# A change to a kernel

A Trainium2 kernel in raw Bass. Each change is traced through the code before it is run; then its result is given, and at the end why.

## The inputs

From the reference program:

~~~python
D_MODEL = 1024
BATCH = 1
SEQ = 2048
DEPTH = 1
EPS = 1e-6
NEG_INF = -1e30
ATTN_HEADS = 8
ATTN_KV_HEADS = 2
ATTN_HEAD_DIM = 64
ATTN_WIDTH = ATTN_HEADS * ATTN_HEAD_DIM
ATTN_KV_WIDTH = ATTN_KV_HEADS * ATTN_HEAD_DIM
WINDOW = 128
BLOCK = 128
NUM_BUCKETS = 32
MAX_DISTANCE = 128
GLA_HEADS = 4
GLA_KEY_DIM = 64
GLA_VALUE_DIM = 128
GLA_KEY_WIDTH = GLA_HEADS * GLA_KEY_DIM
GLA_WIDTH = GLA_HEADS * GLA_VALUE_DIM
GLA_GATE_RANK = 16
GLA_GATE_NORMALIZER = 16.0
GLA_CHUNK = 64
MIX_WIDTH = ATTN_WIDTH + GLA_WIDTH
SPLIT_SIZES = (ATTN_WIDTH, ATTN_KV_WIDTH, ATTN_KV_WIDTH, ATTN_WIDTH,
               GLA_KEY_WIDTH, GLA_KEY_WIDTH, GLA_WIDTH, GLA_WIDTH, GLA_GATE_RANK)
N_IN = sum(SPLIT_SIZES)
kernel_name = "hybrid_swa_sink_gla_parallel_heads"
_drawn_inputs = setup_inputs
def setup_inputs(seed: int = 0) -> dict:
    key = jax.random.key(seed)
    ks = jax.random.split(key, 11)
    nrm = jax.random.normal
    return {
        "x": nrm(ks[0], (BATCH, SEQ, D_MODEL), jnp.float32),
        "norm_gain": 1.0 + 0.01 * nrm(ks[1], (DEPTH, D_MODEL), jnp.float32),
        "w_in": nrm(ks[2], (DEPTH, D_MODEL, N_IN), jnp.float32) * D_MODEL ** -0.5,
        "w_gate_up": nrm(ks[3], (DEPTH, GLA_GATE_RANK, GLA_KEY_WIDTH), jnp.float32) * GLA_GATE_RANK ** -0.5,
        "b_gate": 0.1 * nrm(ks[4], (DEPTH, GLA_KEY_WIDTH), jnp.float32),
        "rel_bias": 0.1 * nrm(ks[5], (NUM_BUCKETS, ATTN_HEADS), jnp.float32),
        "sinks": 0.5 * nrm(ks[6], (DEPTH, ATTN_HEADS), jnp.float32),
        "gla_norm_gain": 1.0 + 0.01 * nrm(ks[7], (DEPTH, GLA_VALUE_DIM), jnp.float32),
        "w_out": nrm(ks[8], (DEPTH, MIX_WIDTH, D_MODEL), jnp.float32) * MIX_WIDTH ** -0.5,
        "final_norm_gain": 1.0 + 0.01 * nrm(ks[9], (D_MODEL,), jnp.float32),
    }
def setup_inputs(seed=0):
    import zlib
    import numpy as np
    out = dict(_drawn_inputs(seed))
    spreads = {}
    factors = {'norm_gain': 6.528,
     'b_gate': 3.321,
     'rel_bias': 8.0,
     'sinks': 8.0,
     'gla_norm_gain': 8.0,
     'final_norm_gain': 5.703}
    for name, (base, spread) in spreads.items():
        noise = np.random.default_rng([zlib.crc32(name.encode()), seed]).standard_normal(out[name].shape)
        drawn = base * np.exp(spread * noise) if base else spread * noise
        out[name] = __import__('jax').numpy.asarray(drawn.astype(out[name].dtype))
    for name, factor in factors.items():
        out[name] = (out[name] * factor).astype(out[name].dtype)
    return out
~~~

## The kernel

This version passes the check below. Parts that the changes do not touch are left out, as marked.

~~~python
from contextlib import ExitStack
import numpy as np
import concourse.bass as bass
from concourse import mybir
F32 = mybir.dt.float32
F32R = mybir.dt.float32r
BF16 = mybir.dt.bfloat16
ALU = mybir.AluOpType
ACT = mybir.ActivationFunctionType
P = 128
D = 1024
S = 2048
T = S // P
KT = D // P
# ... lines 15 to 20 left out
GH, GK, GV, GR, GC = 4, 64, 128, 16, 64
# ... lines 22 to 29 left out
N_IN = C_R + GR
HALF = KT // 2
NW = 512
G_ZA, G_ZG, G_KV, G_Q, G_QK, G_V, G_OUT0, G_OUT1 = range(8)
# ... lines 34 to 51 left out
def a_filled(t, k):
    return 9 * t + (k - 3)
def a_bank(k):
# ... lines 55 to 66 stand in the diff
    if isinstance(t, int) and t == T:
        return 4 * t - 4 + g
    return 4 * t + (g - 2)
def acc_prior(t, g):
    if isinstance(t, int) and t == 0:
        return 0
    if isinstance(t, int) and t == T:
        return 2 * t + (g - 4) // 2
    return 2 * t + (g // 2 - 1)
def is_t(t, n):
    return isinstance(t, int) and t == n
def steps(eng, body):
    body(0, 0)
    body(1, 1)
    with eng.Fori(2, T - 2, 2) as t:
# ... lines 82 to 85 left out
def hybrid_block(nc, x, norm_gain, w_in, w_gate_up, b_gate, rel_bias, sinks, gla_norm_gain, w_out,
                 final_norm_gain, out):
    x_t = x.rearrange("o (t p) d -> (o t) p d", p=P)
    out_t = out.rearrange("o (t p) d -> (o t) p d", p=P)
# ... lines 90 to 95 stand in the diff
            return ctx.enter_context(nc.sbuf_tensor(name, shape, dt))
        def bank(name):
            return ctx.enter_context(nc.psum_tensor(name, [P, 512], F32))
        def sem(name):
            return ctx.enter_context(nc.semaphore(name))
        w_block = [sb(f"w_block{i}", [P, 2, KT, NW], F32R) for i in range(3)]
        xb = sb("xb", [P, 2, D])
        ht = sb("ht", [P, 2, 2, KT, P], F32R)
# ... lines 104 to 106 left out
        stage_r = sb("stage_r", [P, KT, GR])
        ident = sb("ident", [P, P])
# ... lines 109 to 115 left out
        w_r = sb("w_r", [P, KT, 2 * GR], F32R)
        r_t = sb("r_t", [2 * GR + 1, P])
        w_up = sb("w_up", [2 * GR + 1, GKW])
# ... lines 119 to 128 left out
        x_loaded = [sem(f"x_loaded{i}") for i in range(2)]
# ... lines 130 to 145 left out
        ss_ready = sem("ss_ready")
        ms_ready = sem("ms_ready")
# ... lines 148 to 153 stand in the diff
            eng.sem_inc(held, 1)
        def square_x(act, n, slot, loads):
            act.wait_ge(x_loaded[slot], loads)
            nc.scalar.activation(junk[:], xb[:, slot, :], ACT.Square,
                                 accum_out=ss[:, slot:slot + 1]).then_inc(ss_ready, 1)
        def rstd_x(pool, n, slot):
            pool.wait_ge(ss_ready, n + 1)
            hold(pool)
            nc.gpsimd.tensor_scalar(ms[:, slot:slot + 1], ss[:, slot:slot + 1], 1.0 / D, EPS,
                                    ALU.mult, ALU.add).then_inc(ms_ready, 1)
            pool.wait_ge(ms_ready, n + 1)
            nc.gpsimd.tensor_tensor(rstd[:, slot:slot + 1], ms[:, slot:slot + 1], half[:, 0:1],
                                    ALU.pow).then_inc(rstd_ready, 1)
        def scale_x(dve, n, slot):
            dve.wait_ge(rstd_ready, n + 1)
            nc.vector.tensor_scalar(xb[:, slot, :], xb[:, slot, :], rstd[:, slot:slot + 1], None,
                                    ALU.mult).then_inc(h_ready, 1)
        def raw_pair(g, i):
            if g == G_OUT1:
                return raw_out[:, i % 2]
            return raw_w[:, i]
        def load_raw(sp, g, i):
            c0, n = G_COLS[g]
            if g == G_OUT1:
# ... lines 178 to 201 left out
        def split_hi(act, g, kts):
            for kt in kts:
                raw, dst, gain = split_views(g, kt)
                if g >= G_QK and kt == 0:
                    act.wait_ge(acc_filled, 4 * T - (3, 2, 0, 0)[g - G_QK])
                if g == G_OUT1 and kt == 0:
                    act.wait_ge(w_lo, split_count(G_OUT0, KT - 1))
                if g == G_OUT1:
                    act.wait_ge(raw_out_loaded[(kt // 2) % 2], 32 * (kt // 4 + 1))
                else:
                    act.wait_ge(raw_loaded[kt // 2], 32 * (g + 1))
                nc.scalar.activation(dst[:, 0], raw, ACT.Copy, scale=gain).then_inc(w_hi, 1)
        def split_lo(dve, g, kts):
            for kt in kts:
                raw, dst, gain = split_views(g, kt)
                dve.wait_ge(w_hi, split_count(g, kt))
                nc.vector.scalar_tensor_tensor(out=dst[:, 1], in0=raw, scalar=gain, in1=dst[:, 0].bitcast(F32),
                                               op0=ALU.mult, op1=ALU.subtract).then_inc(w_lo, 1)
        def split_r_hi():
            nc.scalar.wait_ge(raw_r_loaded, 16)
            for kt in range(KT):
                nc.scalar.activation(w_r[:, kt, 0:GR], stage_r[:, kt, :], ACT.Copy,
                                     scale=gain_col[:, kt:kt + 1]).then_inc(w_r_hi, 1)
        def split_r_lo():
            for kt in range(KT):
                nc.vector.wait_ge(w_r_hi, kt + 1)
# ... lines 228 to 233 stand in the diff
        oa = bank("oa")
        with ExitStack() as pa:
# ... lines 236 to 252 left out
            acc_filled = sem("acc_filled")
            acc_drained = [sem(f"acc_drained{i}") for i in range(2)]
            tp_filled = sem("tp_filled")
# ... lines 256 to 276 left out
            def a_data(eng, t, k):
                eng.wait_ge(tp_drained[a_bank(k)], a_prior(t, k) + 1)
        with ExitStack() as pb:
# ... lines 280 to 284 left out
            mix_t = sbb("mix_t", [P, 2, KT, P], F32R)
# ... lines 286 to 310 left out
            rb = tp[2]
# ... lines 312 to 317 left out
            b_acc_filled = sem("b_acc_filled")
            b_acc_drained = [sem(f"b_acc_drained{i}") for i in range(2)]
            b_tp_filled = sem("b_tp_filled")
            b_tp_drained = [sem(f"b_tp_drained{i}") for i in range(2)]
            r_filled = sem("r_filled")
            rt_copied = sem("rt_copied")
# ... lines 324 to 344 left out
            mix_hi = sem("mix_hi")
# ... lines 346 to 356 left out
            def b_data(eng, t, k):
                eng.wait_ge(b_tp_drained[k % 2], b_prior(t, k) + 1)
# ... lines 359 to 361 left out
        with nc.Block() as block:
            @block.sync
            def _(sp):
                sp.dma_start(xb[:, 0, :], x_t[0]).then_inc(x_loaded[0], 16)
# ... lines 366 to 369 left out
                sp.dma_start(xb[:, 1, :], x_t[1]).then_inc(x_loaded[1], 16)
# ... lines 371 to 375 left out
                sp.dma_start(w_up[0:GR, :], w_gate_up[0]).then_inc(const_loaded, 16)
                sp.dma_start(w_up[GR:2 * GR, :], w_gate_up[0]).then_inc(const_loaded, 16)
                sp.dma_start(w_up[2 * GR:, :], b_gate).then_inc(const_loaded, 16)
                for g in (G_ZG, G_KV, G_Q):
# ... lines 380 to 388 left out
                sp.wait_ge(tp_filled, 2)
                sp.dma_start(xb[:, 0, :], x_t[2]).then_inc(x_loaded[0], 16)
                sp.dma_start(stage_r[:], w_in_k[:, :, C_R:N_IN]).then_inc(raw_r_loaded, 16)
# ... lines 392 to 397 stand in the diff
                    if not (isinstance(t, int) and t == 0):
# ... lines 399 to 407 stand in the diff
                    step(t, 0, t + 3)
# ... lines 409 to 416 left out
                for i in range(2):
                    load_raw(sp, G_OUT1, i)
# ... lines 419 to 421 left out
                sp.dma_start(yb[:, 0, :], x_t[0]).then_inc(y_loaded[0], 16)
                sp.dma_start(gain_row[:], final_norm_gain.partition_broadcast(P))\
                  .then_inc(gain_loaded_b, 16)
                sp.wait_ge(mixa_stored, 16 * T)
# ... lines 426 to 431 stand in the diff
                        sp.dma_start(out_t[t - 2], yb[:, p, :]).then_inc(out_stored[p], 16)
                    if is_t(t, T):
                        return
                    if not is_t(t, 0):
                        settle(sp)
                        sp.wait_ge(b_tp_filled, b_filled(t, 1))
                        sp.dma_start(mix[:], mix_dram[t]).then_inc(mix_loaded, 16)
                        if not is_t(t, 1):
# ... lines 440 to 457 stand in the diff
                sp.dma_start(out_t[T - 1], yb[:, (T - 1) % 2, :]).then_inc(out_stored[(T - 1) % 2], 16)
# ... lines 459 to 461 left out
            def _(pool):
                nc.gpsimd.memset(half[:], -0.5).then_inc(const_set, 1)
                nc.gpsimd.memset(ident[:], 0.0).then_inc(ident_set, 1)
                pool.wait_ge(ident_set, 1)
                nc.gpsimd.affine_select(out=ident[:], in_=ident[:], compare_op=ALU.not_equal,
                                        fill=1.0, base=0, pattern=[[-1, P]],
                                        channel_multiplier=1).then_inc(ident_set, 1)
                nc.gpsimd.memset(r_t[:], 1.0).then_inc(const_set, 1)
# ... lines 470 to 473 left out
                rstd_x(pool, 0, 0)
# ... lines 475 to 484 left out
                def step(t, p):
                    first = isinstance(t, int) and t == 0
                    tail = isinstance(t, int) and t == T
                    if not tail:
                        rstd_x(pool, t + 1, 1 - p)
# ... lines 490 to 492 left out
                        if not (isinstance(t, int) and t < 2):
# ... lines 494 to 504 left out
                    if not tail:
                        pool.wait_ge(rec_ready, 4 * t + 4)
                        pool.wait_ge(acc_drained[1], 2 * t + 1)
                        if not (isinstance(t, int) and t < 2):
# ... lines 509 to 519 left out
                def step(t, p):
                    if not is_t(t, 0):
                        pool.wait_ge(at_copied, t)
                        hold(pool)
                        nc.gpsimd.affine_select(
                            out=a_t[:], in_=a_t[:], compare_op=ALU.is_ge, fill=0.0, base=0,
# ... lines 526 to 533 stand in the diff
                        nc.gpsimd.tensor_scalar(ms4[:], ss4[:], 1.0 / GV, EPS, ALU.mult, ALU.add)\
                            .then_inc(ms4_ready, 1)
# ... lines 536 to 554 left out
            def _(act):
                nc.scalar.preload_act_table_set("natural_log_exp_and_others")
# ... lines 557 to 562 stand in the diff
                                         ACT.Copy).then_inc(h_hi, 1)
                split_hi(act, G_ZA, range(2))
                for j in range(2):
                    act.wait_ge(tp_filled, j + 1)
                    nc.scalar.activation(ht[:, 0, 0, HALF * j:HALF * j + HALF, :],
                                         tp[j][:, :].rearrange("p (k c) -> p k c", c=P),
                                         ACT.Copy).then_inc(h_hi, 1)
                split_hi(act, G_ZA, range(2, KT))
                split_hi(act, G_ZG, range(KT))
                def step(t, p):
                    first = isinstance(t, int) and t == 0
                    second = isinstance(t, int) and t == 1
                    tail = isinstance(t, int) and t == T
                    cols = P if second else 2 * P
                    if not tail:
                        square_x(act, t + 1, 1 - p, 8 * t + (16 if p == 0 else 24))
                    if not first:
                        act.wait_ge(tp_filled, a_filled(t, 0))
                        nc.scalar.activation(q2t[:, 0:4, :], tp[a_bank(0)][:, :].rearrange(
                            "p (h c) -> p h c", c=P), ACT.Copy).then_inc(tp_drained[a_bank(0)], 1)
                    def exp_z(j):
                        act.wait_ge(acc_filled, 4 * t + (j + 1))
# ... lines 585 to 588 left out
                        nc.scalar.activation(ez[:, 2 + j, :], acc[j][:, :], ACT.Copy)\
# ... lines 590 to 596 left out
                    def probs_t_out(j):
                        act.wait_ge(tp_filled, a_filled(t, 2 + j))
                        b = a_bank(2 + j)
                        src = tp[b][:, :].rearrange("p (h s c) -> p h s c", h=2, s=2)
                        nc.scalar.activation(probs_t[:, 2 * j:2 * j + 2, 0:cols // P, :], src[:, :, 0:cols // P, :],
                                             ACT.Copy).then_inc(tp_drained[b], 1)
                    last = isinstance(t, int) and t == T - 1
                    if not tail:
                        exp_z(0)
                    if first:
                        split_hi(act, G_KV, range(KT))
                    if last:
                        split_hi(act, G_QK, range(2))
                    if tail:
                        split_hi(act, G_V, range(4, 8))
                    if not first:
                        exps(0)
                    if last:
                        split_hi(act, G_QK, range(2, 4))
# ... lines 616 to 622 left out
                    if first:
                        split_hi(act, G_Q, range(KT))
                    if not first:
                        probs_t_out(2)
                    if last:
                        split_hi(act, G_QK, range(4, 8))
                    if not tail:
                        h_part_hi(t, 0, 1 - p)
                        h_part_hi(t, 1, 1 - p)
                        act.wait_ge(tp_filled, a_filled(t, 8))
                        nc.scalar.activation(k2t[:, :, p, :, :], tp[a_bank(8)][:, :].rearrange(
                            "p (s h c) -> p s h c", s=2, h=AKV), ACT.Copy)\
                            .then_inc(tp_drained[a_bank(8)], 1)
                        act.wait_ge(acc_filled, 4 * t + 4)
                        if not first:
                            act.wait_ge(tp_filled, a_filled(t, 1))
                        nc.scalar.activation(q2[:, :, 0:AD], acc[1][:, :].rearrange(
                            "p (h d) -> p h d", d=AD), ACT.Copy, scale=AD ** -0.5).then_inc(q_hi, 1)
                    if is_t(t, T - 2):
                        split_r_hi()
                    if last:
                        split_hi(act, G_V, range(4))
                steps(act, step)
                pass_a_done(act)
                def hi_part(t, k, dst, counter):
                    act.wait_ge(b_tp_filled, b_filled(t, k))
                    nc.scalar.activation(dst, tp[k % 2][:, :].rearrange("p (k c) -> p k c", c=P),
                                         ACT.Copy).then_inc(counter, 1)
                def square_y(t, p):
# ... lines 652 to 671 stand in the diff
                            "p (j c) -> p j c", c=P), ACT.Copy)
# ... lines 673 to 679 stand in the diff
                                             scale=GK ** -0.5)
                        nc.scalar.activation(qk[:, GKW:], acc[0][:, GKW:], ACT.Copy)\
                            .then_inc(b_acc_drained[0], 1)
                        act.wait_ge(r_filled, 2 * t + 2)
                        if not first:
                            act.wait_ge(ls_ready, t)
                        y = rb[:, 256:512]
                        nc.scalar.activation(l_b[:], y, ACT.Abs).then_inc(l_ready, 1)
                        act.wait_ge(l_ready, 3 * t + 1)
# ... lines 689 to 695 stand in the diff
                        nc.scalar.activation(fexp[:], fsum[:], ACT.Exp, scale=1.0 / GATE_NORM)\
                            .then_inc(fexp_ready, 1)
                    if not first:
                        act.wait_ge(o_filled, t)
                        if not is_t(t, 1):
# ... lines 701 to 704 left out
                    if not tail:
# ... lines 706 to 708 left out
                        nc.scalar.activation(e_dn[:], bb, ACT.Exp, scale=-1.0 / GATE_NORM)\
# ... lines 710 to 724 stand in the diff
                square_y(T + 1, 1)
            @block.vector
            def _(dve):
                nc.vector.memset(line, NEG).then_inc(line_set, 1)
                nc.vector.memset(zline, 0.0).then_inc(line_set, 1)
                scale_x(dve, 0, 0)
                dve.wait_ge(ident_set, 2)
                nc.vector.tensor_copy(ident_r[:], ident[:]).then_inc(ident_set, 1)
                split_lo(dve, G_ZA, range(2))
                for j in range(2):
                    dve.wait_ge(h_hi, j + 1)
                    nc.vector.tensor_tensor(ht[:, 0, 1, HALF * j:HALF * j + HALF, :],
                                            tp[j][:, :].rearrange("p (k c) -> p k c", c=P),
                                            ht[:, 0, 0, HALF * j:HALF * j + HALF, :].bitcast(F32),
                                            ALU.subtract).then_inc(tp_drained[j], 1)
                split_lo(dve, G_ZA, range(2, KT))
                split_lo(dve, G_ZG, range(KT))
                def step(t, p):
                    first = isinstance(t, int) and t == 0
                    second = isinstance(t, int) and t == 1
                    tail = isinstance(t, int) and t == T
# ... lines 746 to 761 left out
                    def recip(j, c):
                        dve.wait_ge(e1_ready, 2 * t + (j + 1))
                        nc.vector.reciprocal(ez[:, j, 256 * c:256 * c + 256],
                                             ez[:, j, 256 * c:256 * c + 256]).then_inc(rec_ready, 1)
                    def probs_t_out(j):
                        dve.wait_ge(tp_filled, a_filled(t, 2 + j))
                        b = a_bank(2 + j)
                        src = tp[b][:, :].rearrange("p (h s c) -> p h s c", h=2, s=2)
                        nc.vector.tensor_copy(probs_t[:, 2 * j:2 * j + 2, 0:cols // P, :],
                                              src[:, :, 0:cols // P, :]).then_inc(tp_drained[b], 1)
                    if not tail:
                        scale_x(dve, t + 1, 1 - p)
                    last_tile = isinstance(t, int) and t == T - 1
                    if first:
                        split_lo(dve, G_KV, range(KT))
                        split_lo(dve, G_Q, range(KT))
                    if not first:
                        dve.wait_ge(tp_filled, a_filled(t, 1))
                        nc.vector.tensor_copy(q2t[:, 4:8, :], tp[a_bank(1)][:, :].rearrange(
                            "p (h c) -> p h c", c=P)).then_inc(tp_drained[a_bank(1)], 1)
                        if tail:
                            split_lo(dve, G_V, range(4, 6))
# ... lines 784 to 786 left out
                    if last_tile:
                        split_lo(dve, G_QK, range(2))
                    if tail:
                        split_lo(dve, G_V, range(6, 8))
                    if not (first or tail):
                        recip(0, 0)
# ... lines 793 to 796 left out
                    if last_tile:
                        split_lo(dve, G_QK, range(2, 4))
                    if not (first or tail):
                        recip(0, 1)
# ... lines 801 to 808 left out
                    if last_tile:
                        split_lo(dve, G_QK, range(4, 8))
                    if not tail:
                        if not first:
                            recip(1, 0)
                        dve.wait_ge(acc_filled, 4 * t + 3)
                        if not first:
                            dve.wait_ge(tp_filled, a_filled(t, 0))
# ... lines 817 to 835 left out
                    if not tail:
                        for k in range(2):
                            dve.wait_ge(h_hi, 2 * t + (3 + k))
                            nc.vector.tensor_tensor(
                                ht[:, 1 - p, 1, HALF * k:HALF * k + HALF, :],
                                tp[a_bank(6 + k)][:, :].rearrange("p (k c) -> p k c", c=P),
                                ht[:, 1 - p, 0, HALF * k:HALF * k + HALF, :].bitcast(F32),
                                ALU.subtract).then_inc(tp_drained[a_bank(6 + k)], 1)
# ... lines 844 to 857 stand in the diff
                        split_lo(dve, G_V, range(4))
# ... lines 859 to 861 left out
                def lo_part(t, k, dst, hi, counter, count):
                    dve.wait_ge(counter, count)
                    nc.vector.tensor_tensor(dst, tp[k % 2][:, :].rearrange("p (k c) -> p k c", c=P),
                                            hi.bitcast(F32), ALU.subtract).then_inc(b_tp_drained[k % 2], 1)
                def finish(t, p):
                    if is_t(t, 2):
                        dve.wait_ge(gain_loaded_b, 16)
                    dve.wait_ge(rsy_ready, t - 1)
                    nc.vector.scalar_tensor_tensor(out=yb[:, p, :], in0=yb[:, p, :], scalar=rsy[:, p:p + 1],
                                                   in1=gain_row[:], op0=ALU.mult, op1=ALU.mult)\
# ... lines 872 to 879 stand in the diff
                        dve.wait_ge(u_filled, t)
                        dve.wait_ge(state_ready, 2 * t)
# ... lines 882 to 889 stand in the diff
                                                       in1=l_b[:], op0=ALU.min, op1=ALU.subtract)\
# ... lines 891 to 901 left out
                            .then_inc(fsum_ready, 1)
# ... lines 903 to 909 stand in the diff
                        dve.wait_ge(fexp_ready, t + 1)
                        if not first:
                            dve.wait_ge(x_state, t)
# ... lines 913 to 918 stand in the diff
                            last = nc.vector.tensor_tensor(mix_g[:, o], o_b[o], mix_g[:, o], ALU.mult)
                        last.then_inc(mix_ready, 1)
                        lo_part(t, 1, mix_t[:, 1, HALF:KT, :], mix_t[:, 0, HALF:KT, :], mix_hi, 2 * t)
                    if not tail:
                        dve.wait_ge(decay_ready, t + 1)
                        dve.wait_ge(b_tp_filled, b_filled(t, 2))
                        nc.vector.tensor_tensor(q_dec[:], tp[0][:, 0:2 * P].rearrange(
# ... lines 926 to 936 stand in the diff
                        for g in range(2):
                            dve.wait_ge(b_acc_filled, acc_use(t, 2 + g) + 1)
# ... lines 939 to 946 left out
            def _(pe):
                def h_transposes(t, k, slot, xslot):
                    b = a_bank(6 + k)
                    for c in range(4):
                        kt = HALF * k + c
                        last = nc.tensor.transpose(tp[b][:, c * P:(c + 1) * P],
                                                   xb[:, xslot, kt * P:(kt + 1) * P], ident[:])
                    last.then_inc(tp_filled, 1)
                def project_b(b, g, p, kts, unsplit):
                    for kt in kts:
                        if unsplit:
                            pe.wait_ge(w_lo, split_count(g, kt))
                        for i, (a, w) in enumerate(((0, 0), (0, 1), (1, 0))):
                            last = nc.tensor.matmul(acc[b][:, :], ht[:, p, a, kt, :],
                                                    w_home[g][:, w, kt, :],
                                                    start=(kt == 0 and i == 0), stop=(kt == KT - 1 and i == 2))
                    if KT - 1 in kts:
                        last.then_inc(b_acc_filled, 1)
                def project_r(p):
                    for kt in range(KT):
                        for s in range(2):
                            last = nc.tensor.matmul(rb[0:2 * GR, 0:P], w_r[:, kt, :], ht[:, p, s, kt, :],
                                                    start=(kt == 0 and s == 0), stop=(kt == KT - 1 and s == 1))
                    last.then_inc(r_filled, 1)
                pe.wait_ge(ident_set, 2)
                pe.wait_ge(h_ready, 1)
                for j in range(2):
                    for c in range(4):
                        kt = HALF * j + c
                        last = nc.tensor.transpose(tp[j][:, c * P:(c + 1) * P],
                                                   xb[:, 0, kt * P:(kt + 1) * P], ident[:])
                    last.then_inc(tp_filled, 1)
                def step(t, p):
                    first = isinstance(t, int) and t == 0
                    second = isinstance(t, int) and t == 1
                    tail = isinstance(t, int) and t == T
                    def project(g, halves):
                        b, n = g % 2, G_COLS[g][1]
                        if 0 in halves and not (first and g < 2):
                            pe.wait_ge(acc_drained[b], 2 * t + g // 2)
                        for half_ in halves:
                            for kt in range(HALF * half_, HALF * half_ + HALF):
                                if first:
                                    pe.wait_ge(w_lo, split_count(g, kt))
                                hi, lo = ht[:, p, 0, kt, :], ht[:, p, 1, kt, :]
                                for i, (a, w) in enumerate(((hi, 0), (hi, 1), (lo, 0))):
                                    last = nc.tensor.matmul(acc[b][:, 0:n], a, w_home[g][:, w, kt, :],
                                                            start=(kt == 0 and i == 0),
                                                            stop=(kt == KT - 1 and i == 2))
                        if 1 in halves:
                            last.then_inc(acc_filled, 1)
                    def q_transposes(k):
# ... lines 999 to 1004 left out
                        last.then_inc(tp_filled, 1)
# ... lines 1006 to 1021 left out
                    def probs_transposes(j):
# ... lines 1023 to 1029 left out
                        last.then_inc(tp_filled, 1)
                    def attend(h0):
# ... lines 1032 to 1035 left out
                        for h in range(h0, h0 + 4):
                            if h % 2 == 0:
                                a_data(pe, t, 2 + h // 2)
# ... lines 1039 to 1045 left out
                    if tail:
                        for k in range(2):
                            a_data(pe, t - 1, 6 + k)
# ... lines 1049 to 1071 left out
                    else:
                        for k in range(2):
                            a_data(pe, t - 1, 6 + k)
                    project(G_ZA, (0,))
# ... lines 1076 to 1078 left out
                    project(G_ZA, (1,))
                    if not first:
                        scores(0)
                    project(G_ZG, (0,))
                    if not first:
                        scores(4)
                    project(G_ZG, (1,))
# ... lines 1086 to 1088 left out
                    project(G_KV, (0,))
# ... lines 1090 to 1093 left out
                    project(G_KV, (1,))
                    if not first:
                        attend(4)
                    pe.wait_ge(h_ready, t + 2)
# ... lines 1098 to 1104 stand in the diff
                        for h in range(AKV):
                            last = nc.tensor.matmul(
                                tp[a_bank(8)][:, (2 * s + h) * P:(2 * s + h + 1) * P],
# ... lines 1108 to 1118 stand in the diff
                    def output(g, kts):
                        if 0 in kts:
                            acc_free(2 + g)
                        for kt in kts:
                            if second:
                                pe.wait_ge(w_lo, split_count(G_OUT0 + g, kt))
                            for i, (a, w) in enumerate(((0, 0), (0, 1), (1, 0))):
                                last = nc.tensor.matmul(acc[g][:, :], mix_t[:, a, kt, :],
# ... lines 1127 to 1129 left out
                        if KT - 1 in kts:
                            last.then_inc(b_acc_filled, 1)
                    def mix_transposes():
                        tp_free(0)
                        pe.wait_ge(mix_loaded, 16 * t)
                        for c in range(HALF):
                            last = nc.tensor.transpose(tp[0][:, c * P:(c + 1) * P],
# ... lines 1137 to 1143 stand in the diff
                        for b in range(3):
# ... lines 1145 to 1155 stand in the diff
                            pe.wait_ge(x_state, t - 1)
                            pe.wait_ge(at_copied, t - 1)
# ... lines 1158 to 1164 left out
                    if not (first or tail):
# ... lines 1166 to 1172 stand in the diff
                            rows = slice(GK * (h % 2), GK * (h % 2) + GK)
# ... lines 1174 to 1180 left out
                    if not tail:
                        pe.wait_ge(rt_copied, t + 1)
                        for j in range(2):
                            last = nc.tensor.matmul(rb[:, 256 + j * P:256 + (j + 1) * P],
                                                    w_up[:, j * P:(j + 1) * P], r_t[:],
# ... lines 1186 to 1193 stand in the diff
                        pe.wait_ge(state_ready, 2 * t)
# ... lines 1195 to 1204 left out
                        else:
                            mix_transposes()
# ... lines 1207 to 1209 left out
                    if not first:
                        tp_free(1)
                        pe.wait_ge(mix_ready, t)
                        for c in range(HALF):
                            last = nc.tensor.transpose(tp[1][:, c * P:(c + 1) * P],
                                                       mix[:, AW + c * P:AW + (c + 1) * P], ident[:])
                        last.then_inc(b_tp_filled, 1)
                    if not tail:
                        tp_free(2)
                        acc_data(pe, t, 0)
                        for c in range(4):
                            last = nc.tensor.transpose(tp[0][:, c * P:(c + 1) * P],
                                                       qk[:, c * P:(c + 1) * P], ident[:])
                        last.then_inc(b_tp_filled, 1)
# ... lines 1224 to 1246 stand in the diff
                        last.then_inc(b_tp_filled, 1)
# ... lines 1248 to 1252 left out
def kernel(**inputs):
# ... lines 1254 to 1259 left out
    for name in _INS:
        a = _np.ascontiguousarray(inputs[name])
        arrays[f"in_{name}_dram"] = a
        args.append(nc.dram_tensor(f"in_{name}_dram", a.shape, _mybir.dt.from_np(a.dtype),
                                   kind="ExternalInput").ap())
    args.append(nc.dram_tensor("out_0_dram", (1, S, D), F32, kind="ExternalOutput").ap())
# ... lines 1266 to 1268 left out
~~~

## The check

Each version is built for the chip and then run in the instruction-level simulator with its race detector on. The run must end, and the outputs must be finite and agree with the reference within bounds. A version can fail by a data race, a semaphore race, a deadlock, NaN or inf, wrong values, a read of memory that it has not written, or a refusal by the build. The simulator fills memory that was never written with NaN and refuses most reads of bytes that still belong to an earlier tile.

## Change 1, to the kernel above

~~~diff
--- before.py
+++ after.py
@@ -55,12 +55,10 @@
     return (k + 2) % 3
 def a_prior(t, k):
     return 3 * t + (k - 4) // 3
-def b_short(t, k):
-    return isinstance(t, int) and (t == T or (t == T - 1 and k == 5))
 def b_filled(t, k):
-    return 6 * t + (k - (3 if b_short(t, k) else 1))
+    return 4 * t + (k - 1)
 def b_prior(t, k):
-    return 3 * t + (k // 2 - (2 if b_short(t, k) else 1))
+    return 2 * t + (k // 2 - 1)
 def acc_use(t, g):
     if isinstance(t, int) and t == 0:
         return g
@@ -90,6 +88,7 @@
     w_in_k = w_in.rearrange("l (k p) n -> (l p) k n", p=P)
     w_out_k = w_out.rearrange("l (k p) n -> (l p) k n", p=P)
     mix_dram = nc.dram_tensor("mix_scratch", (T, P, D), F32).ap()
+    ht_dram = nc.dram_tensor("ht_scratch", (T, P, 2 * KT * P), F32).ap()
     line_dram = nc.dram_tensor("bias_lines", (AH, P, 3 * P), F32)
     with ExitStack() as ctx:
         def sb(name, shape, dt=F32):
@@ -148,6 +147,8 @@
         rstd_ready = sem("rstd_ready")
         h_ready = sem("h_ready")
         h_hi = sem("h_hi")
+        ht_stored = sem("ht_stored")
+        ht_loaded = [sem(f"ht_loaded{i}") for i in range(2)]
         def settle(eng):
             eng.wait_ge(ident_set, 2)
         def hold(eng):
@@ -228,6 +229,8 @@
                 nc.vector.scalar_tensor_tensor(
                     out=w_r[:, kt, GR:], in0=stage_r[:, kt, :], scalar=gain_col[:, kt:kt + 1],
                     in1=w_r[:, kt, 0:GR].bitcast(F32), op0=ALU.mult, op1=ALU.subtract).then_inc(w_r_lo, 1)
+        def ht_bytes(slot):
+            return ht[:, slot].rearrange("p s k c -> p (s k c)").bitcast(F32)
         acc = [bank(f"acc{i}") for i in range(2)]
         tp = [bank(f"tp{i}") for i in range(3)]
         sc = [bank(f"sc{i}") for i in range(2)]
@@ -392,6 +395,11 @@
                 for i in range(HALF):
                     load_raw(sp, G_QK, i)
                 def step(t, p, index):
+                    if not is_t(t, 0):
+                        settle(sp)
+                        a_data(sp, t - 1, 7)
+                        a_data(sp, t - 1, 6)
+                        sp.dma_start(ht_dram[t], ht_bytes(p)).then_inc(ht_stored, 16)
                     settle(sp)
                     sp.wait_ge(gate_ready, 2 * t + 2)
                     sp.dma_start(mix_dram[t, :, AW:D], gate_g[:, p, :]).then_inc(gate_stored, 16)
@@ -399,9 +407,10 @@
                         settle(sp)
                         sp.wait_ge(mixa_ready, t)
                         sp.dma_start(mix_dram[t - 1, :, 0:AW], mixa[:, 1 - p, :]).then_inc(mixa_stored, 16)
-                    settle(sp)
-                    sp.wait_ge(tp_filled, a_filled(t, 7))
-                    sp.dma_start(xb[:, 1 - p, :], x_t[index]).then_inc(x_loaded[1 - p], 16)
+                    if not (isinstance(t, int) and t > T - 3):
+                        settle(sp)
+                        sp.wait_ge(tp_filled, a_filled(t, 7))
+                        sp.dma_start(xb[:, 1 - p, :], x_t[index]).then_inc(x_loaded[1 - p], 16)
                 step(0, 0, 3)
                 step(1, 1, 4)
                 with sp.Fori(2, T - 4, 2) as t:
@@ -426,6 +435,14 @@
                 sp.wait_ge(gate_stored, 16 * T)
                 sp.dma_start(mix[:], mix_dram[0]).then_inc(mix_loaded, 16)
                 def step(t, p):
+                    if not (isinstance(t, int) and t >= T - 1):
+                        if is_t(t, 0):
+                            sp.wait_ge(ht_stored, 16 * (T - 1))
+                            sp.wait_ge(acc_filled, 4 * T)
+                        else:
+                            settle(sp)
+                            sp.wait_ge(b_acc_filled, acc_use(t - 1, 1) + 1)
+                        sp.dma_start(ht_bytes(1 - p), ht_dram[t + 1]).then_inc(ht_loaded[1 - p], 16)
                     if not (isinstance(t, int) and t < 2):
                         settle(sp)
                         sp.wait_ge(y_scaled, t - 1)
@@ -440,18 +457,14 @@
                             settle(sp)
                             sp.wait_ge(out_stored[p], 8 * t if p == 0 else 8 * t - 8)
                         sp.dma_start(yb[:, p, :], x_t[t]).then_inc(y_loaded[p], 16)
-                    if not (isinstance(t, int) and t > T - 4):
-                        settle(sp)
-                        sp.wait_ge(b_tp_filled, b_filled(t, 4))
-                        sp.dma_start(xb[:, 1 - p, :], x_t[t + 3]).then_inc(x_loaded[1 - p], 16)
                 step(0, 0)
                 for i in range(2, HALF):
                     load_raw(sp, G_OUT1, i)
                 step(1, 1)
-                with sp.Fori(2, T - 4, 2) as t:
+                with sp.Fori(2, T - 2, 2) as t:
                     step(t, 0)
                     step(t + 1, 1)
-                for t in range(T - 4, T + 1):
+                for t in range(T - 2, T + 1):
                     step(t, t % 2)
                 settle(sp)
                 sp.wait_ge(y_scaled, T)
@@ -526,8 +539,6 @@
                             pattern=[[0, 2], [0, 2], [1, P]], channel_multiplier=-1).then_inc(at_masked, 1)
                     if not (isinstance(t, int) and t < 2):
                         scale_y(t, p)
-                    if not (isinstance(t, int) and t >= T - 1):
-                        rstd_x(pool, t + (T + 1), 1 - p)
                     if not is_t(t, 0):
                         pool.wait_ge(ss4_ready, 4 * t)
                         hold(pool)
@@ -557,6 +568,8 @@
                 square_x(act, 0, 0, 16)
                 act.wait_ge(gain_loaded, 16)
                 def h_part_hi(t, k, slot):
+                    if k == 0 and not (isinstance(t, int) and t < 2):
+                        act.wait_ge(ht_stored, 16 * t - 16)
                     act.wait_ge(tp_filled, a_filled(t, 6 + k))
                     nc.scalar.activation(ht[:, slot, 0, HALF * k:HALF * k + HALF, :],
                                          tp[a_bank(6 + k)][:, :].rearrange("p (k c) -> p k c", c=P),
@@ -652,20 +665,16 @@
                     act.wait_ge(b_acc_drained[1], acc_prior(t - 1, 3) + 1)
                     nc.scalar.activation(junk_y[:], yb[:, p, :], ACT.Square,
                                          accum_out=ssy[:, p:p + 1]).then_inc(ssy_ready, 1)
-                def r_out(t):
-                    act.wait_ge(r_filled, 2 * t + 1)
-                    nc.scalar.activation(r_t[0:2 * GR, :], rb[0:2 * GR, 0:P], ACT.Copy)\
-                        .then_inc(rt_copied, 1)
                 def step(t, p):
                     first, tail = is_t(t, 0), is_t(t, T)
+                    if tail:
+                        hi_part(t, 0, mix_t[:, 0, 0:HALF, :], mix_hi)
                     if not (isinstance(t, int) and t < 2):
                         square_y(t, p)
-                    if first:
-                        r_out(t)
-                    if not (isinstance(t, int) and t >= T - 1):
-                        square_x(act, t + (T + 1), 1 - p, 8 * t + 8 * T + (16 if p == 0 else 24))
-                    if not (first or tail):
-                        r_out(t)
+                    if not tail:
+                        act.wait_ge(r_filled, 2 * t + 1)
+                        nc.scalar.activation(r_t[0:2 * GR, :], rb[0:2 * GR, 0:P], ACT.Copy)\
+                            .then_inc(rt_copied, 1)
                     if not first:
                         act.wait_ge(at_filled, t)
                         nc.scalar.activation(a_t[:, 0, :, :], at[0][:, 0:2 * P].rearrange(
@@ -673,7 +682,7 @@
                         nc.scalar.activation(a_t[:, 1, :, :], at[1][:, 0:2 * P].rearrange(
                             "p (j c) -> p j c", c=P), ACT.Copy).then_inc(at_copied, 1)
                     if is_t(t, 1):
-                        split_hi(act, G_OUT1, range(KT))
+                        split_hi(act, G_OUT1, range(HALF))
                     if not tail:
                         act.wait_ge(b_acc_filled, acc_use(t, 0) + 1)
                         nc.scalar.activation(qk[:, 0:GKW], acc[0][:, 0:GKW], ACT.Copy,
@@ -689,7 +698,7 @@
                         nc.scalar.activation(l_b[:], l_b[:], ACT.Exp, scale=-1.0).then_inc(l_ready, 1)
                         act.wait_ge(l_ready, 3 * t + 2)
                         nc.scalar.activation(l_b[:], l_b[:], ACT.Ln, bias=1.0).then_inc(l_ready, 1)
-                    if not first:
+                    if not (first or tail):
                         hi_part(t, 0, mix_t[:, 0, 0:HALF, :], mix_hi)
                     if not tail:
                         act.wait_ge(fsum_ready, t + 1)
@@ -710,15 +719,14 @@
                             .then_inc(decay_ready, 1)
                         act.wait_ge(b_acc_filled, acc_use(t, 1) + 1)
                         nc.scalar.activation(vb[:], acc[1][:, :], ACT.Copy).then_inc(b_acc_drained[1], 1)
+                    if is_t(t, 1):
+                        split_hi(act, G_OUT1, range(HALF, KT))
                     if not first:
                         hi_part(t, 1, mix_t[:, 0, HALF:KT, :], mix_hi)
-                    if not (isinstance(t, int) and t >= T - 1):
-                        for k in range(2):
-                            hi_part(t, 3 + k, ht[:, 1 - p, 0, HALF * k:HALF * k + HALF, :], h_hi)
                     if first:
                         split_hi(act, G_OUT0, range(KT))
                     if not tail:
-                        act.wait_ge(b_tp_filled, b_filled(t, 5))
+                        act.wait_ge(b_tp_filled, b_filled(t, 3))
                         nc.scalar.activation(k_tok[:], tp[1][:, 0:2 * P].rearrange(
                             "p (j c) -> p j c", c=P), ACT.Copy).then_inc(b_tp_drained[1], 1)
                 steps(act, step)
@@ -844,14 +852,17 @@
                         if first:
                             recip(0, 0)
                             recip(0, 1)
-                            recip(1, 0)
-                        recip(1, 1)
+                        else:
+                            recip(1, 1)
                         dve.wait_ge(q_hi, t + 1)
                         nc.vector.scalar_tensor_tensor(
                             out=q2[:, :, AD:2 * AD],
                             in0=acc[1][:, :].rearrange("p (h d) -> p h d", d=AD), scalar=AD ** -0.5,
                             in1=q2[:, :, 0:AD].bitcast(F32), op0=ALU.mult, op1=ALU.subtract)\
                             .then_inc(acc_drained[1], 1)
+                    if first:
+                        recip(1, 0)
+                        recip(1, 1)
                     if is_t(t, T - 2):
                         split_r_lo()
                     if last_tile:
@@ -872,8 +883,8 @@
                         .then_inc(y_scaled, 1)
                 def step(t, p):
                     first, tail = is_t(t, 0), is_t(t, T)
-                    if not (isinstance(t, int) and t >= T - 1):
-                        scale_x(dve, t + (T + 1), 1 - p)
+                    if tail:
+                        lo_part(t, 0, mix_t[:, 1, 0:HALF, :], mix_t[:, 0, 0:HALF, :], mix_hi, 2 * t - 1)
                     if not (isinstance(t, int) and t < 2):
                         finish(t, p)
                     if not (first or tail):
@@ -882,8 +893,6 @@
                         if is_t(t, 1):
                             split_lo(dve, G_OUT1, range(HALF))
                         nc.vector.tensor_tensor(state_x[:], u_b, state[:], ALU.add).then_inc(x_state, 1)
-                        if is_t(t, 1):
-                            split_lo(dve, G_OUT1, range(HALF, KT))
                     if not tail:
                         dve.wait_ge(l_ready, 3 * t + 3)
                         nc.vector.scalar_tensor_tensor(out=ls_b[:], in0=rb[:, 256:512], scalar=0.0,
@@ -903,7 +912,7 @@
                         nc.vector.tensor_tensor(b_b[:, :, 0, :], b_b[:, :, 0, :],
                                                 bl[:, p, :, 0:1].to_broadcast((P, 2, GC)),
                                                 ALU.subtract).then_inc(b_mid, 1)
-                    if not first:
+                    if not (first or tail):
                         lo_part(t, 0, mix_t[:, 1, 0:HALF, :], mix_t[:, 0, 0:HALF, :], mix_hi, 2 * t - 1)
                         dve.wait_ge(o_filled, t)
                     if not tail:
@@ -913,6 +922,8 @@
                         for j in range(2):
                             nc.vector.tensor_scalar(state[:, j, :], state_x[:, j, :], fexp[:, j:j + 1], None,
                                                     ALU.mult).then_inc(state_ready, 1)
+                    if is_t(t, 1):
+                        split_lo(dve, G_OUT1, range(HALF, KT))
                     if not first:
                         dve.wait_ge(mixg_scaled, t)
                         for o in range(2):
@@ -926,11 +937,6 @@
                             "p (j c) -> p j c", c=P), e_up[:], ALU.mult)
                         nc.vector.tensor_tensor(k_dec[:], tp[0][:, 2 * P:4 * P].rearrange(
                             "p (j c) -> p j c", c=P), e_dn[:], ALU.mult).then_inc(b_tp_drained[0], 1)
-                    if not (isinstance(t, int) and t >= T - 1):
-                        for k in range(2):
-                            lo_part(t, 3 + k, ht[:, 1 - p, 1, HALF * k:HALF * k + HALF, :],
-                                    ht[:, 1 - p, 0, HALF * k:HALF * k + HALF, :], h_hi,
-                                    2 * t + (2 * T + 3 + k))
                     if first:
                         split_lo(dve, G_OUT0, range(KT))
                     if not first:
@@ -1098,7 +1104,7 @@
                     for k in range(2):
                         pe.wait_ge(tp_drained[a_bank(6 + k)], a_prior(t, 6 + k))
                         h_transposes(t, k, 1 - p, 1 - p)
-                    project(G_Q, (0,))
+                    project(G_Q, (0, 1) if first else (0,))
                     pe.wait_ge(tp_drained[a_bank(8)], a_prior(t, 8))
                     pe.wait_ge(acc_drained[0], 2 * t + 2)
                     for s in range(2):
@@ -1108,11 +1114,11 @@
                                 k2[:, s, h, :, :].rearrange("p c d -> p (c d)"), ident_r[:],
                                 start=True, stop=True)
                     last.then_inc(tp_filled, 1)
-                    project(G_Q, (1,))
+                    if not first:
+                        project(G_Q, (1,))
                 steps(pe, step)
                 def step(t, p):
                     first, second, tail = is_t(t, 0), is_t(t, 1), is_t(t, T)
-                    last_prep = isinstance(t, int) and t >= T - 1
                     def acc_free(g):
                         if not (first or (second and acc_prior(t, g) < 1)):
                             pe.wait_ge(b_acc_drained[g % 2], acc_prior(t, g))
@@ -1137,7 +1143,7 @@
                                                        mix[:, c * P:(c + 1) * P], ident[:])
                         last.then_inc(b_tp_filled, 1)
                     def tp_free(k):
-                        if not (first and k < 4):
+                        if not (first and k >= 2):
                             pe.wait_ge(b_tp_drained[k % 2], b_prior(t, k))
                     if first:
                         pe.wait_ge(mixa_ready, T)
@@ -1145,11 +1151,12 @@
                             pe.wait_ge(tp_drained[b], 3 * T + (1, 1, 0)[b])
                     if not tail:
                         if not first:
-                            for k in range(2):
-                                b_data(pe, t - 1, 3 + k)
+                            pe.wait_ge(ht_loaded[p], 8 * t + (0 if p == 0 else 8))
                         if not first:
                             pe.wait_ge(ls_ready, t)
                             project_r(p)
+                    if tail:
+                        mix_transposes()
                     if not first:
                         b_data(pe, t - 1, 2)
                         if not second:
@@ -1166,7 +1173,7 @@
                         acc_free(0)
                         project_b(0, G_QK, p, range(HALF), False)
                     if not (first or tail):
-                        b_data(pe, t - 1, 5)
+                        b_data(pe, t - 1, 3)
                         acc_data(pe, t - 1, 1)
                         pe.wait_ge(at_copied, t)
                         for h in range(GH):
@@ -1186,8 +1193,7 @@
                                                     start=True, stop=True)
                         last.then_inc(r_filled, 1)
                     if tail:
-                        mix_transposes()
-                        pe.wait_ge(b_tp_drained[0], b_prior(t, 0) + 1)
+                        b_data(pe, t, 0)
                         output(0, range(HALF))
                     if not first:
                         pe.wait_ge(at_masked, t)
@@ -1224,23 +1230,11 @@
                     if not (first or tail):
                         b_data(pe, t, 0)
                         output(0, range(HALF))
-                    if not last_prep:
-                        pe.wait_ge(h_ready, t + (T + 2))
-                        for k in range(2):
-                            tp_free(3 + k)
-                            for c in range(HALF):
-                                kt = HALF * k + c
-                                last = nc.tensor.transpose(tp[(3 + k) % 2][:, c * P:(c + 1) * P],
-                                                           xb[:, 1 - p, kt * P:(kt + 1) * P], ident[:])
-                            last.then_inc(b_tp_filled, 1)
                     if not first:
                         b_data(pe, t, 1)
                         output(0, range(HALF, KT))
                     if not tail:
-                        if last_prep:
-                            b_data(pe, t, 1)
-                        else:
-                            tp_free(5)
+                        tp_free(3)
                         b_data(pe, t, 2)
                         for j in range(2):
                             last = nc.tensor.transpose(tp[1][:, j * P:(j + 1) * P], k_dec[:, j, :], ident[:])
~~~

### Trace

1. Hunks in order.
- `b_filled`/`b_prior` go from 6/3 to 4/2 per step, and `b_short` goes.
- `ht_dram` [T, P, 2·KT·P], `ht_stored`, `ht_loaded[2]` and `ht_bytes` are added.
- SP pass A stores ht, and x loads stop after t = T-3.
- SP pass B loads ht and drops x loads; the Fori range grows to T-2.
- Pool drops `rstd_x` in pass B.
- Act waits on `ht_stored` in `h_part_hi`. In pass B it drops the h work, inlines `r_out`, moves the tail `hi_part` first and splits G_OUT1 in two places.
- DVE reorders `recip` at t=0, drops the h work and moves `lo_part` and split_lo.
- PE projects all of G_Q before the k2 transposes at t=0, drops the h transposes, waits on `ht_loaded`, moves the tail `mix_transposes` up and uses k=3 for the k_dec transposes.

2. Fill counts. PE fills k=2,3 at step 0 (counts 1, 2), and k=0,1,2,3 in that order afterwards.
- b_filled(0,2)=1 and (0,3)=2. Step 1 gives 3,4,5,6, which matches 4+(k-1).
- After step 15 the count is 62. The tail wants 63 for k=0 and 64 for k=1, and PE makes just these two.

3. Drain counts. Bank 0 serves k=0,2 and bank 1 serves k=1,3.
- b_prior(0,2)=b_prior(0,3)=0; (1,0)=1; (1,2)=2; (16,0)=31=1+2·15. All agree.
- `tp_free(3)` at t≥1 asks b_tp_drained[1] ≥ 2t, which is the drain of k=1 in step t. The removed `b_data(pe, t, 1)` therefore has its cover.
- For first, k=2,3 skip the wait, but the pass A `tp_drained` waits `3 * T + (1, 1, 0)[b]` precede.

4. Pass A store. At step t, `a_data(sp, t - 1, 7)` and the k=6 wait ask for the DVE low-part drains of step t-1.
- The banks are 0 and 2. At t=1, bank 0 needs a_prior(0,7)+1=2 (preamble 1, k=7 at t=0), and bank 2 needs 1.
- The low part itself waits `h_hi`, so both halves of tile t in slot p are written before the store.

5. Slot reuse in pass A. Act at step t writes tile t+1 over tile t-1, whose store is number t-1, so `16 * t - 16` is the right number. At t=2 it is 16, and at t=15 it is 224.
- DVE writes the low half only after `h_hi`, so it inherits the wait.
- PE's reads of tile t-1 precede its later transposes in its own stream.

6. Can the 16(t-1) wait be met by store t? Store t may be issued while store t-1 is unfinished, since SP does not wait between them. The DMA page of the Trainium skill warns that in-flight DMAs sharing one semaphore can fill each other's count.
- Both stores cover 128 partitions on the same queue, a whole step apart, with other SP waits between. By then store t-1 has normally landed long ago.
- This remains a possible semaphore race. No printed line orders store t-1's completion before store t's issue. The gate and mixa stores also share one semaphore across two slots, but the lines that wait on them in the loop are left out. The risk stays open.

7. x loads. Step t loads tile t+3, and at T-3=13 the index 16 should wrap to tile 0 in slot 0; the tail call is left out. `square_x` at t=15 waits x_loaded[0] ≥ 8·15+24=144, nine loads (tiles 0,2,…,14,16). The count fits, and nothing in pass B reads xb any more. At t=15 h_part writes ht slot 0 with tile 0, so ht_dram[0] is never needed.

8. Pass B loads. Step 0 waits ht_stored 240 = 16·15 stores (t=1..15), all issued, and acc_filled 64, so PE's reads of tile 15 in slot 1 are done. It then loads tile 1.
- Step t≥1 waits acc_use(t-1,1)+1: t=1 gives 2 (QK0, V0); t=2 gives 4; a middle trip t=8 gives 28. V of tile t-1 is then complete, and QK lies earlier, as does `project_r` from t=2 on.
- PE waits `8 * t + (0 if p == 0 else 8)`: t=1→16, t=2→16, t=3→32, t=15→128. Slot 1 gets tiles 1,3,…,15, eight loads.
- The last load is t=14, tile 15. No row outside 1..15 is read.

9. Operand of the DMA. `ht_bytes(slot)` is [P, 2048] after merging contiguous dims, bitcast to F32, against an F32 DRAM row of 2048, so there is no cast on SP's queue. 8 KiB per partition is moved. The bits were rounded by Act and DVE writing F32R, so they return unchanged. The Trainium skill does not say whether the build objects to an F32R operand brought by a DMA.

10. Does the t=0 reorder in pass A lock? PE now finishes G_Q before the k2 transposes.
- G_Q needs acc_drained[1] ≥ 1 (ZG) and w_lo for G_Q. Act does `split_hi(act, G_Q…)` before `h_part_hi`, and DVE does split_lo near the top. Neither waits on tp_filled of k=8.
- Act then waits k=8 and acc_filled 4, and both come. DVE's `recip(1, ·)` follows the q drain. rec_ready still reaches 4 in slot order.

11. G_OUT1 split at pass B step 1. Act splits kt 0..3 after at_copied. DVE splits them after u_filled, and SP then refills raw_out for pairs 2,3 ahead of its own step 1. Of SP's steps, PE step 1 needs only ht_loaded[1]=16, from step 0.
- Act splits kt 4..7 after copying V. DVE waits for that before `mix_ready`. Would PE wait on mix_ready before V? `acc_use` places V before out0, and the printed lines from the k=1 transposes up to out0's end hold no V projection. V therefore lies earlier, and the ring does not close.
- w_lo keeps ascending order: OUT0, then both halves of OUT1. PE's out1 waits per kt.

12. Tail. PE's `mix_transposes` waits b_tp_drained[0] ≥ 31 and mix_loaded 256 (tile 15, loaded in SP step 15).
- Act's `hi_part(T,0)` comes first and waits 63; DVE's lo waits mix_hi 31. Neither needs square_y or finish.
- Overwriting mix_t needs out1 of step 15 to have been read. By `acc_use` it is the last use of its step, and the PSUM page of the Trainium skill says matmuls complete in program order. The line that issues out1 is left out.

13. Removed waits. The old h_ready and b_data(3+k) waits only served the h transposes. The ht data now comes through `ht_loaded`, and k_tok's wait moves to `b_data(pe, t - 1, 3)`, 2t-1, which is right. SP's `t - 2` stores and y loads keep their guards over the wider Fori.

14. Weighing. No certain fault appears; counts, order and slots all agree. The riskiest new access is the Act overwrite of an ht slot still being stored, closed by `act.wait_ge(ht_stored, 16 * t - 16)`, with the shared semaphore as the remaining doubt (C), then the F32R producer rule (H). The forecast is a pass.

Verdict before the run: it passes the check (chance of passing: 75 in 100).

### Result

The version failed with a semaphore race.

~~~text
SemaphoreRace: Activation (I-986) waits for semaphore $127 ht_stored >= 16, which can be met by SP (I-140) (incremented it to 16) and also by SP (I-170) (incremented it to 32): on hardware the wait may pass after either.
~~~

## Trying a fix

Step 6 found this as risk C. Activation I-986 is the `16 * t - 16` wait at t=2. SP I-140, reaching 16, is the store of tile 1; SP I-170, reaching 32, is the store of tile 2. Nothing orders tile 2's issue after tile 1's completion.

~~~diff
--- before.py
+++ after.py
@@ -398,4 +398,6 @@
                     if not is_t(t, 0):
                         settle(sp)
+                        if not is_t(t, 1):
+                            sp.wait_ge(ht_stored, 16 * t - 16)
                         a_data(sp, t - 1, 7)
                         a_data(sp, t - 1, 6)
~~~

SP now issues store t only after stores 1 to t-1 have counted 16(t-1), so every later increment follows those that Act counts. The new wait asks only for stores already issued, so it closes no ring; the last one asks 224. The final wait for 240 is unchanged. `ht_loaded` is already split by slot, with reuse behind `b_acc_filled`. What remains is a second fault hidden in pass B's new order. Chance of passing: 80 in 100.

The patched version passed the check.

The pass confirms that waiting for store t-1 before issuing store t makes Act's count sound, and that no second fault was hidden from the check; the patched version was not run on a chip. It cures the fault. It gives up the overlap of consecutive ht stores, and SP's gate, mixa and x transfers of a step now queue behind that wait as well. No other printed place needs mending.

## Why change 1 failed

A wait for at least a count is safe against an increment it did not count when that increment is ordered after the wait, or after the increments that it counted; here neither held. On the chip a DMA's increments arrive singly from up to 16 engines, so increments of a later store can make up the count while an engine still works on the earlier one. Act may thus overwrite bytes that the earlier store has not read. Before the change no DMA read ht.

The trace in hindsight. Step 6 reached the very line and the very rule and left the risk open, but played it down: "By then store t-1 has normally landed long ago." Timing was taken for order, although the same step wrote that "No printed line orders store t-1's completion before store t's issue." That sentence already was the finding. SP's waits between the two stores (`gate_ready`, `mixa_ready`, `tp_filled`) say nothing about the earlier store.

Step 5 is right that 16(t-1) counts the stores, but a right total does not identify which store raised it. Step 14 then named `act.wait_ge(ht_stored, 16 * t - 16)` as the line that closes the risk, when it is the faulty wait, and ranked the race as a mere doubt. The step 8 wait of 240 is sound, since only all fifteen stores together reach it.

Step 13 lists the removed waits but misses one: the change also drops DVE's tail wait on `o_filled`. The patched version leaves it out and passed, so the check found no fault there; that `mixg_scaled` covers it is likely, but rests on left-out lines. Step 13 is also wrong that the `b_data(3+k)` waits only served the h transposes: `b_data(pe, t - 1, 3 + k)` stood before `project_r(p)` and guarded PE's reads of ht, which `ht_loaded[p]` now guards.

The F32R doubt of steps 9 and 14 did not show: the patched version keeps `ht_bytes`, and the check accepted it.

To carry over. When a change spills a double-buffered slot by DMA and a wait with a partial count guards its reuse, check whether the next DMA on that semaphore can be issued before the wait has passed and before the counted DMAs have completed; if it can, and nothing else shows the waiting engine that the counted ones are complete, make the issuer wait for them first, or give each slot its own semaphore.
